# A change to a kernel

A Trainium2 kernel in Tile. Each change is traced through the code before it is run; then its result is given, and at the end why.

## The inputs

From the reference program:

~~~python
D_MODEL = 1024
BATCH = 1
SEQ = 256
DEPTH = 1
GRID_W = 64
N_MEM = 256
EPS = 1e-6
ATT_HEADS = 8
ATT_KV_HEADS = 2
ATT_HEAD_DIM = 64
ATT_WIDTH = ATT_HEADS * ATT_HEAD_DIM
KV_WIDTH = ATT_KV_HEADS * ATT_HEAD_DIM
ROPE_THETA = 10000.0
Q_BLOCK = 128
SGU_GROUPS = 4
SGU_WIDTH = 512
SGU_GROUP_CH = SGU_WIDTH // SGU_GROUPS
SGU_CHUNK = 128
IN_COLS = ATT_WIDTH + 2 * KV_WIDTH + 2 * SGU_WIDTH + 2 * D_MODEL
X_HEADS = 4
X_HEAD_DIM = 128
X_WIDTH = X_HEADS * X_HEAD_DIM
N_GROUPS = 4
EXPERTS_PER_GROUP = 4
N_EXPERTS = N_GROUPS * EXPERTS_PER_GROUP
TOP_K = 2
D_EXPERT = 512
DEPTH_2 = 2
N_MIXERS = 2
SB_HEADS = 16
SB_HEAD_DIM = D_MODEL // SB_HEADS
RET_HEADS = 8
RET_QK_DIM = D_MODEL // RET_HEADS
RET_V_DIM = 2 * RET_QK_DIM
RET_CHUNK = 128
ROPE_BASE = 10000.0
N_EXPERTS_2 = 16
EXPERTS_PER_GROUP_2 = N_EXPERTS_2 // N_GROUPS
D_EXPERT_2 = D_MODEL // 2
N_SB = (DEPTH_2 + 1) // 2
N_RET = DEPTH_2 // 2
DEEPNORM_ALPHA = (2 * DEPTH_2) ** 0.25
LN_EPS = 1e-5
def setup_inputs(seed=0):
    out = dict(first_inputs(seed))
    for name, value in second_inputs(seed + 1).items():
        if name != "x":
            out[name + "_2"] = value
    return out
def setup_inputs(seed=0):
    import zlib
    import numpy as np
    out = dict(_drawn_inputs(seed))
    spreads = {}
    factors = {'b_rg': 2.683, 'ret_gn_g_2': 8.0, 'router_b_2': 8.0}
    for name, (base, spread) in spreads.items():
        noise = np.random.default_rng([zlib.crc32(name.encode()), seed]).standard_normal(out[name].shape)
        drawn = base * np.exp(spread * noise) if base else spread * noise
        out[name] = __import__('jax').numpy.asarray(drawn.astype(out[name].dtype))
    for name, factor in factors.items():
        out[name] = (out[name] * factor).astype(out[name].dtype)
    return out
~~~

## The kernel

This version passes the check below. Parts that the changes do not touch are left out, as marked.

~~~python
from contextlib import ExitStack
import numpy as np
import concourse.bass as bass
from concourse import mybir
F32 = mybir.dt.float32
F32R = mybir.dt.float32r
I32 = mybir.dt.int32
AF = mybir.ActivationFunctionType
ALU = mybir.AluOpType
AX = mybir.AxisListType.X
PSUM = bass.MemoryType.PSUM
P = 128
D = 1024
EPS = 1e-6
LN_EPS = 1e-5
ALPHA = float((2 * 2) ** 0.25)
BIG = 1e30
XP, NX = 5, 4
DEPTH = 2
RING = 15
C_ID, C_TRI, C_NTRI, C_IOTA = 0, 128, 256, 384
C_SELA = 644
C_INVF = 645
C_COS, C_SIN = 646, 710
C_KEY16, C_KEY4 = 774, 790
C_ONE, C_NONE = 794, 795
C_SELW = 796
C_SELJ = 859
C_UNIT = 891
NCST = 907
V_GMIX, V_GCROSS, V_GMEM, V_GMOE = 0, 8, 16, 24
V_C, V_GN, V_BS = 32, 40, 56
V_ADAB = 60
V_WR1, V_WR2 = 124, 380
V_B1, V_B2 = 636, 637
V_GF = 638
V_LNG, V_LNB = 646, 678
NVEC = 710
R_GFINAL, R_LNG, R_LNB, R_ADAG, R_SGU, R_MISC = 0, 2, 10, 18, 26, 28
M_GQ, M_GK = 0, 64
class Stream:
    def __init__(self, k, units, look):
        self.k, self.units, self.look = k, units, look
        self.tiles, self.ready, self.done, self.end = [], {}, 0, None
        self.of = {w: [i for i, u in enumerate(units) if (u[1] == "a") == w] for w in (False, True)}
    def load(self):
        i = len(self.tiles)
        t = self.k.b8(f"w{i}")
        self.k.nc.sync.dma_start(t[:], self.units[i][0])
        self.tiles.append(t)
    def fill(self, n, end=None):
        while len(self.tiles) - self.done < n and len(self.tiles) < (end or len(self.units)):
            self.load()
    def pop(self, ada):
        i = self.of[ada].pop(0)
        while len(self.tiles) <= i:
            self.load()
        self.done += 1
        if self.look:
            self.fill(self.look, self.end)
        return i
    def raw(self, ada=False):
        i = self.pop(ada)
        t = self.tiles[i]
        self.tiles[i] = None
        return t[:].rearrange("p (a b) -> p a b", a=4)
    def _split(self, i, h):
        k = self.k
        w = self.tiles[i][:, h * 1024 : (h + 1) * 1024]
        if h:
            self.tiles[i] = None
        hl = k.b8(f"hl{i}", F32R)
        wh, wl = hl[:, 0:1024], hl[:, 1024:2048]
        k.nc.scalar.copy(wh, w)
        k.nc.vector.tensor_sub(wl, w, wh.bitcast(F32))
        self.ready[i, h] = hl
    def split_ahead(self, n, h0=0):
        for j, i in enumerate(self.of[False][: n + 1]):
            if i >= len(self.tiles) or self.units[i][1] == "m":
# ... lines 80 to 98 left out
class Kernel:
    def __init__(self, ctx, tc, ap, dbg=None, stop=None):
# ... lines 101 to 106 left out
        self.pc = mk("pc", 1)
        self.mmp = mk("mm", 4, space=PSUM)
        self.auxp = mk("aux", 4, space=PSUM)
        self.n = 0
    def nm(self, s):
        self.n += 1
        return f"{s}_{self.n}"
    def b8(self, name, dt=F32, shape=(P, 2048)):
        return self.p8.tile(list(shape), dt, tag="b8", name=self.nm(name))
    def b4(self, name, dt=F32, shape=(P, 1024)):
        return self.p4.tile(list(shape), dt, tag="b4", name=self.nm(name))
    def b2(self, name, dt=F32, shape=(P, 512)):
        return self.p2.tile(list(shape), dt, tag="b2", name=self.nm(name))
    def sm(self, name, shape, dt=F32, tag=None, bufs=None):
        w = int(np.prod(shape[1:]))
        w = 1 << (w - 1).bit_length()
        if tag is None:
            tag, bufs = f"s{w}", bufs or (12 if w <= 32 else 3)
        return self.ps_.tile(list(shape), dt, tag=tag, name=self.nm(name), bufs=bufs or 2)
    def keep(self, name, shape, dt=F32):
        return self.pc.tile(list(shape), dt, tag=name, name=name)
    def mm(self, name="mm"):
        return self.mmp.tile([P, 512], F32, tag="mm", name=self.nm(name))
    def aux(self, name="ax"):
        return self.auxp.tile([P, 512], F32, tag="ax", name=self.nm(name))
    def dump(self, name, ap):
        if self.dbg is not None and name in self.dbg:
            self.nc.gpsimd.dma_start(self.dbg[name], ap)
    def cst(self, a, n=1):
        return self.C[:, a : a + n]
# ... lines 137 to 142 left out
    def rsqrt(self, ms, n, name):
# ... lines 144 to 147 left out
        nc.scalar.activation(y[:], y[:], AF.Exp, scale=-0.5)
        nc.vector.tensor_mul(t[:], y[:], y[:])
        nc.vector.tensor_mul(t[:], t[:], ms)
        nc.vector.tensor_scalar(t[:], t[:], -0.5, 1.5, ALU.mult, ALU.add)
        nc.vector.tensor_mul(y[:], y[:], t[:])
        return y
    def stats(self, x, name, st=None):
        nc = self.nc
        if st is None:
# ... lines 157 to 166 left out
    def part_stats(self, x, st, t, n):
        self.nc.vector.bn_stats(st[:, 2 * t + n, :], x[:, t * D + n * 512 : t * D + (n + 1) * 512])
    def rms(self, x, name, st=None):
# ... lines 170 to 173 left out
        nc.vector.scalar_tensor_tensor(ms[:], ms[:], EPS, mv[:, :, 1], ALU.add, ALU.add)
        return self.rsqrt(ms[:], 2, name)
    def normed(self, x, name, st=None, out=None):
        nc = self.nc
        r = self.rms(x, name, st)
        xn = self.b8(name + "n") if out is None else out
        for t in range(2):
            nc.vector.tensor_scalar(xn[:, t * D : (t + 1) * D], x[:, t * D : (t + 1) * D], r[:, t : t + 1], None, ALU.mult)
        return xn
    def rowbc(self, out, r, c0, n):
        r, c0 = r + c0 // 512, c0 % 512
        self.nc.tensor.matmul(out, self.C[:32, C_ID + r : C_ID + r + 1].to_broadcast([32, P]), self.rows[:, c0 : c0 + n], start=True, stop=True)
    def trans(self, src, name, nk, scale=None, shift=None, parts=True, full=False):
        nc = self.nc
        H = L = Y = None
        if parts:
            H = self.b8(name + "H", F32R, (P, nk, 256)) if nk > 4 else self.b4(name + "H", F32R, (P, nk, 256))
            L = self.b8(name + "L", F32R, (P, nk, 256)) if nk > 4 else self.b4(name + "L", F32R, (P, nk, 256))
        if full:
            Y = self.b8(name + "Y", F32, (P, nk, 256))
        for k2 in range(0, nk, 2):
            ps = self.aux(name)
            for k in (k2, k2 + 1):
                for t in range(2):
                    o = (k - k2) * 256 + t * P
                    nc.tensor.transpose(ps[:, o : o + P], src(t, k), self.ident)
            for k in (k2, k2 + 1):
                pv = ps[:, (k - k2) * 256 : (k - k2 + 1) * 256]
                sc = 1.0 if scale is None else (scale if isinstance(scale, float) else scale(k))
                if full or shift is not None:
                    yt = None if full else self.b2(name + "y", F32, (P, 256))
                    y = Y[:, k, :] if full else yt[:]
                    if k % 2:
                        nc.vector.tensor_scalar(y, pv, sc, 0.0 if shift is None else shift(k), ALU.mult, ALU.add)
                    elif shift is None:
                        nc.scalar.activation(y, pv, AF.Copy, scale=sc)
                    else:
                        nc.scalar.activation(y, pv, AF.Identity, bias=shift(k), scale=sc)
                    if parts:
                        nc.scalar.copy(H[:, k, :], y)
                        nc.vector.tensor_sub(L[:, k, :], y, H[:, k, :].bitcast(F32))
                else:
                    nc.scalar.activation(H[:, k, :], pv, AF.Copy, scale=sc)
# ... lines 217 to 220 left out
        for _ in gen:
# ... lines 222 to 249 left out
        ps = [self.mm("dt") for _ in range(4)]
# ... lines 251 to 278 left out
        self.ident = self.cst(C_ID, P)
# ... lines 280 to 299 left out
        ps = self.aux(name)
# ... lines 301 to 306 left out
    def block1(self):
# ... lines 308 to 312 left out
        hH, hL, _ = self.T(lambda t, k: xn[:, t * D + k * P : t * D + (k + 1) * P], "h", 8, scale=lambda k: self.vec(V_GMIX + k))
# ... lines 314 to 348 left out
        for i, (h0, nh) in enumerate(((0, 8), (8, 2))):
            src = qk[:, :, h0 * 64 : (h0 + nh) * 64].rearrange("p t (h d) -> p t h d", d=64)
            dst = qr[:, :, h0 * 64 : (h0 + nh) * 64].rearrange("p t (h d) -> p t h d", d=64)
            for t in range(2):
                xe, xo = src[:, t, :, 0:32], src[:, t, :, 32:64]
# ... lines 354 to 428 left out
        sH, sL, _ = self.T(lambda t, k: yg[:, t * 512 + k * P : t * 512 + (k + 1) * P], "sg", 4)
# ... lines 430 to 441 left out
        gH, gL, _ = self.T(lambda t, k: mn[:, t * D + k * P : t * D + (k + 1) * P], "g", 8, scale=lambda k: self.vec(V_GMEM + k))
# ... lines 443 to 445 left out
        mH, mL, _ = self.T(lambda t, k: m[:, t * D + k * P : t * D + (k + 1) * P], "m", 8, scale=0.5)
# ... lines 447 to 467 left out
        cH, cL, _ = self.T(lambda t, k: xn[:, t * D + k * P : t * D + (k + 1) * P], "c", 8, scale=lambda k: self.vec(V_GCROSS + k))
# ... lines 469 to 559 left out
    def ada_post(self):
        nc = self.nc
        while self.ada_open:
# ... lines 563 to 583 left out
            else:
                pg = self.aux("adg")
# ... lines 586 to 589 left out
    def row_tile(self, r, add=0.0):
# ... lines 591 to 602 left out
        for _ in range(n):
# ... lines 604 to 612 left out
    def first_max(self, L, n, key, name):
# ... lines 614 to 616 left out
        oh = self.sm(name + "o", [P, 2, n])
# ... lines 618 to 623 left out
    def route(self, lg, first):
# ... lines 625 to 630 left out
        else:
            el = lg[:, :, 0:16]
            m = self.sm("lm", [P, 2])
            nc.vector.tensor_reduce(m[:], el, AX, ALU.max)
# ... lines 635 to 638 left out
            nc.vector.tensor_reduce(s[:], pr[:], AX, ALU.add)
# ... lines 640 to 647 left out
            nc.vector.tensor_reduce(gs[:].rearrange("p t g -> p (t g)"), sums[:], AX, ALU.max)
            goh, _ = self.first_max(gs[:], 4, key4, "g")
        off = self.sm("of", [P, 2, 4])
        nc.vector.tensor_scalar(off[:], goh[:], BIG, -BIG, ALU.mult, ALU.add)
        ml = self.sm("ml", [P, 2, 16])
        for t in range(2):
            e3 = el[:, t].rearrange("p (g e) -> p g e", e=4)
            m3 = ml[:, t].rearrange("p (g e) -> p g e", e=4)
            nc.vector.tensor_mul(m3, e3, goh[:, t].unsqueeze(2).to_broadcast([P, 4, 4]))
            nc.vector.tensor_add(m3, m3, off[:, t].unsqueeze(2).to_broadcast([P, 4, 4]))
        o1, m1 = self.first_max(ml[:], 16, key16, "e")
        nc.vector.scalar_tensor_tensor(ml[:], o1[:], -2 * BIG, ml[:], ALU.mult, ALU.add)
        o2, m2 = self.first_max(ml[:], 16, key16, "f")
        sel = self.sm("sl", [P, 2, 16], F32R)
        nc.vector.tensor_add(sel[:], o1[:], o2[:])
# ... lines 663 to 667 left out
        nc.vector.tensor_scalar(w1[:], w2[:], 1.0, None, ALU.add)
        nc.vector.reciprocal(w1[:], w1[:])
        if first:
# ... lines 671 to 674 left out
            nc.vector.tensor_reduce(gv[:], ge[:], AX, ALU.add)
# ... lines 676 to 678 left out
        cb = self.sm("cb", [P, 2, 16])
        tp = self.sm("ct", [P, 2, 16])
        nc.vector.tensor_mul(cb[:], o1[:], bc(w1, 16))
        nc.vector.tensor_mul(tp[:], o2[:], bc(w2, 16))
        nc.vector.tensor_add(cb[:], cb[:], tp[:])
        yield cb
    def moe(self, xs, sc_v, sh_v, first, x, units, split_done=None, hook=None, st=None, tail=0, nada=(0, 0)):
        nc, tc, S = self.nc, self.tc, self.S
        gate = None
        S.look = 0
# ... lines 689 to 691 left out
        _, _, Y = self.T(lambda t, k: xs[:, t * D + k * P : t * D + (k + 1) * P], "r", 8, scale=col(sc_v), shift=None if sh_v is None else col(sh_v), parts=False, full=True)
        self.ada_post()
        xh, xl = self.split_nat(xs, "xs")
        del xs
        v0, b0 = (V_WR1, V_B1) if first else (V_WR2, V_B2)
        ps, pl = self.aux("lp"), self.aux("lg")
        for r in range(2):
            for j in range(4):
                k = 4 * r + j
                nc.tensor.matmul(ps[32 * j : 32 * j + 32, :256], self.vec(v0 + 32 * k, 32), Y[:, k, :], start=(r == 0), stop=(r == 1), tile_position=(0, 32 * j))
        del Y
        part = self.b2("lpart", F32, (P, 256))
        nc.vector.tensor_scalar(part[:], ps[:, :256], self.vec(b0), None, ALU.add)
        for t in range(2):
            nc.tensor.matmul(pl[:, t * 32 : (t + 1) * 32], part[:, t * P : (t + 1) * P], self.cst(C_SELJ, 32), start=True, stop=True)
# ... lines 707 to 712 left out
        pp = self.aux("pos")
        tri, ones = self.tri[:, :P], self.tri[:, P:]
        for o, ms in ((0, ((tri, 0),)), (16, ((tri, 1), (ones, 0))), (32, ((ones, 0), (ones, 1)))):
            for i, (m, t) in enumerate(ms):
                nc.tensor.matmul(pp[:, o : o + 16], m, sel[:, t, :], start=(i == 0), stop=(i == len(ms) - 1))
        pm = self.sm("pm", [P, 2, 16], tag="pm")
        nc.vector.scalar_tensor_tensor(pm[:], pp[:, 0:32].rearrange("p (t e) -> p t e", t=2), 1.0, sel[:].bitcast(F32), ALU.add, ALU.mult)
        nc.vector.tensor_scalar(pm[:], pm[:], -1.0, None, ALU.add)
        def dispatch(O, xts, px):
            n = len(xts)
            m, w = 4 // n, P * n
            for k0 in range(0, 8, m):
                ps = px(k0 // m)
                for c in range(m):
                    k = k0 + c
                    q = ps[:, c * w : (c + 1) * w]
                    for t in range(2):
                        ww = slice(t * D + k * P, t * D + (k + 1) * P)
                        nc.tensor.matmul(q, xh[:, ww], O[:, t, :], start=(t == 0), stop=False)
                        nc.tensor.matmul(q, xl[:, ww], O[:, t, :], start=False, stop=(t == 1))
                for i, xt in enumerate(xts):
                    xo = xt[:, k0 : k0 + m, :]
                    ip = ps[:].rearrange("p (c s) -> p c s", c=m)[:, :, i * P : (i + 1) * P]
                    nc.vector.tensor_mul(xo, ip, sc_v[:, k0 : k0 + m].unsqueeze(2).to_broadcast([P, m, P]))
                    if sh_v is not None:
                        nc.gpsimd.tensor_add(xo, xo, sh_v[:, k0 : k0 + m].unsqueeze(2).to_broadcast([P, m, P]))
        def prod(out, lhs, ws, c, start, stop):
# ... lines 740 to 742 left out
            for e in range(2):
                nc.tensor.matmul(out[64 * e : 64 * e + 64, :], lhs[:, 64 * e : 64 * e + 64], ws[e][:, c, :], start=start, stop=stop, tile_position=(0, 64 * e))
        def times(xt, get, ps):
            for kh in range(2):
                ws = get()
                for c in range(4):
                    k = kh * 4 + c
                    prod(ps[:], xt[:, k, :], ws, c, k == 0, k == 7)
                del ws
        def hidden(hid, pu, hT, ps):
            nc.vector.tensor_mul(hid[:], hid[:], pu[:])
            for c in range(4):
                nc.tensor.transpose(ps[:, c * P : (c + 1) * P], hid[:, c * P : (c + 1) * P], self.ident)
            nc.scalar.copy(hT[:], ps[:])
        def back(O, o0, PT, ps):
            for t in range(2):
                nc.tensor.transpose(ps[:, t * P : (t + 1) * P], O[:, t, o0 : o0 + P].bitcast(F32), self.ident)
            nc.scalar.copy(PT[:], ps[:, :256])
        def down(hT, get, w, PT, B, last=False):
            for n in range(2):
                ws = get()
                py = B["py"][n]
                for c in range(4):
                    prod(py[:], hT[:, c * P : (c + 1) * P], ws, c, c == 0, c == 3)
                del ws
                yh, yl = B["yh"][n], B["yl"][n]
                if gate is None:
                    nc.scalar.activation(yh[:], py[:], AF.Copy, scale=w)
                    nc.vector.scalar_tensor_tensor(yl[:], py[:], w, yh[:].bitcast(F32), ALU.mult, ALU.subtract)
                else:
                    y = B["y"]
                    nc.vector.scalar_tensor_tensor(y[:], py[:], w, gate[:, n * 512 : (n + 1) * 512], ALU.mult, ALU.mult)
                    nc.scalar.copy(yh[:], y[:])
                    nc.vector.tensor_sub(yl[:], y[:], yh[:].bitcast(F32))
                for t in range(2):
                    pc = B["pc"]
                    nc.tensor.matmul(pc[:], PT[:, t * P : (t + 1) * P], yh[:], start=True, stop=False)
                    nc.tensor.matmul(pc[:], PT[:, t * P : (t + 1) * P], yl[:], start=False, stop=True)
                    a = x[:, t * D + n * 512 : t * D + (n + 1) * 512]
                    nc.vector.tensor_add(a, a, pc[:])
                    if last:
                        self.part_stats(x, st, t, n)
        def tiles():
            return {
                "py": [self.mm("py") for _ in range(2)], "pc": self.mm("pc"), "y": None if gate is None else self.b2("y"),
                "yh": [self.b2("yh", F32R) for _ in range(2)], "yl": [self.b2("yl", F32R) for _ in range(2)],
            }
        def pair_prep(p, cb):
            O = self.b2("O", F32R, (P, 2, 256))
            nc.vector.tensor_tensor(
                O[:].rearrange("p t (e s) -> p t e s", e=4), pm[:, :, 2 * p : 2 * p + 4].unsqueeze(3).to_broadcast([P, 2, 4, 64]),
                self.cst(C_IOTA, 64).unsqueeze(1).unsqueeze(1).to_broadcast([P, 2, 4, 64]), ALU.is_equal)
            xts = [self.b4("XT", F32, (P, 8, P)) for _ in range(2)]
            dispatch(O, xts, lambda k: self.aux("px"))
            return O, xts
        def slot_weights(p, O, cb):
            wsl, pw = self.sm("ws", [P, 2], tag="ws"), self.aux("pw")
            for i in range(2):
                for t in range(2):
                    nc.tensor.matmul(pw[:, i * 16 : (i + 1) * 16], O[:, t, i * P : (i + 1) * P].bitcast(F32), cb[:, t, :], start=(t == 0), stop=(t == 1))
            for i in range(2):
                c = i * 16 + 2 * (p + i)
                nc.vector.tensor_copy(wsl[:64, i : i + 1], pw[:64, c : c + 1])
                nc.vector.tensor_copy(wsl[64:, i : i + 1], pw[64:, c + 1 : c + 2])
            return wsl
        O, xts = pair_prep(0, None)
        cb = self.sm("cbk", [P, 2, 16], tag="cbk")
        nc.vector.tensor_copy(cb[:], next(r)[:])
# ... lines 811 to 825 stand in the diff
            nc.vector.tensor_scalar(oh[:], key[:], m[:, 0:1], None, ALU.is_equal)
            nc.vector.tensor_mul(key[:], oh[:], self.cst(C_UNIT, 16))
            nc.vector.tensor_reduce(m[:, 1:2], key[:], AX, ALU.add)
            nc.vector.tensor_copy(X["ui"][:], m[:, 1:2])
# ... lines 830 to 874 stand in the diff
        S.fill(RING, S.end)
        wsl = None
        for p in range(8):
            if p % 2 == 0:
                if p:
                    O, xts = pair_prep(p, cb)
                wsl = slot_weights(p, O, cb)
            pg, pu, hid, hT, PT = self.mm("pg"), self.mm("pu"), self.b2("hid"), self.b2("hT"), self.b2("PT", F32R, (P, 256))
            times(xts[p % 2], two, pg)
            nc.scalar.activation(hid[:], pg[:], AF.Silu)
            if p == 0 and split_done is not None:
                gate = split_done()
            if p == XP - 1:
                S.look = RING - NX
            times(xts[p % 2], two, pu)
            back(O, p % 2 * P, PT, self.aux("pP"))
            hidden(hid, pu, hT, self.aux("ph"))
            del pg, pu, hid
            if p == 7:
                del xh, xl
                if hook is not None:
                    hook()
            down(hT, two, wsl[:, p % 2 : p % 2 + 1], PT, tiles(), p == 7)
            del hT, PT
            if p == XP - 1:
                extras()
                S.look = RING
                S.fill(RING, S.end)
        S.end, S.look = None, 0
    def norm2(self, x, st, name):
# ... lines 905 to 907 left out
        nc.vector.tensor_scalar(va[:], mv[:, :, 1], LN_EPS, None, ALU.add)
        rs = self.rsqrt(va[:], 2, name)
        for t in range(2):
            o = x[:, t * D : (t + 1) * D]
            nc.vector.tensor_scalar(o, o, mv[:, t, 0:1], rs[:, t : t + 1], ALU.subtract, ALU.mult)
    def last_norm(self, x, st, g, b):
# ... lines 914 to 916 left out
        nc.vector.tensor_scalar(va[:], mv[:, :, 1], LN_EPS, None, ALU.add)
        rs = self.rsqrt(va[:], 2, "nl")
        off = self.sm("nlo", [P, 1])
        nc.vector.scalar_tensor_tensor(off[:], mv[:, 1, 0:1], -1.0, rs[:, 1:2], ALU.mult, ALU.mult)
        for t, n in ((1, 1), (0, 0), (0, 1), (1, 0)):
            c = slice(n * 512, (n + 1) * 512)
            o = x[:, t * D + n * 512 : t * D + (n + 1) * 512]
            if (t, n) == (1, 1):
                nc.scalar.activation(o, o, AF.Identity, bias=off[:], scale=rs[:, 1:2])
                nc.gpsimd.tensor_mul(o, o, g[:, c])
                nc.gpsimd.tensor_add(o, o, b[:, c])
            else:
                nc.vector.scalar_tensor_tensor(o, o, mv[:, t, 0:1], g[:, c], ALU.subtract, ALU.mult)
                nc.vector.scalar_tensor_tensor(o, o, rs[:, t : t + 1], b[:, c], ALU.mult, ALU.add)
            (nc.scalar if t else nc.sync).dma_start(self.ap["out"][t * P : (t + 1) * P, c], o)
    def affine(self, x, g, b, name):
        nc, pin = self.nc, self.tc.keep_in_program_order
        for t in range(2):
            o = x[:, t * D : (t + 1) * D]
            pin(nc.vector.scalar_tensor_tensor(o, o, ALPHA, g[:], ALU.mult, ALU.mult))
            if b is not None:
                pin(nc.vector.scalar_tensor_tensor(o, b[:], ALPHA, o, ALU.mult, ALU.add))
        self.dump(name, x[:])
    def residual(self, x, y, gate, t, n):
        nc = self.nc
        o = x[:, t * D + n * 512 : t * D + (n + 1) * 512]
        tmp = self.b2("rs")
        nc.vector.tensor_mul(tmp[:], y, gate[:, n * 512 : (n + 1) * 512])
        nc.vector.tensor_add(o, o, tmp[:])
    def stick(self, x, rows, gate):
        nc = self.nc
        tT = self.ada[0]
        hH, hL, _ = self.T(lambda t, k: x[:, t * D + k * P : t * D + (k + 1) * P], "b", 8, scale=lambda k: tT[:, 8 + k : 9 + k], shift=lambda k: tT[:, k : k + 1])
        self.ada_post()
        self.S.look = 7
        qT, kT, v = self.b8("qT", F32, (P, 8, 256)), self.b8("kT", F32, (P, 8, 256)), self.b8("v", F32, (P, 2, 1024))
        oH, oL = self.b8("oH", F32R, (P, 8, 256)), self.b8("oL", F32R, (P, 8, 256))
        def proj(i):
            def ev(dst, sc):
                def f(j, ps):
                    nc.scalar.activation(dst[:, i * 4 + j, :], ps, AF.Copy, scale=sc)
# ... lines 958 to 963 left out
        tri, ntri = self.cst(C_TRI, P), self.cst(C_NTRI, P)
        none_ = self.cst(C_NONE).to_broadcast([P, P])
        def zs(c):
            out = [self.aux("z0"), self.aux("z1")]
            for kt in range(2):
                q0 = kt * P
                for i in range(2):
                    r = slice(64 * i, 64 * i + 64)
                    o = out[i][:, 0:256] if kt == 0 else out[i][:, 256:384]
                    nc.tensor.matmul(o, kT[r, c, kt * P : (kt + 1) * P], qT[r, c, q0:256], start=(kt == 0), stop=(kt == 1), tile_position=(64 * i, 0))
            sps = []
            for z in out:
                e = self.b2("se", F32, (P, 384))
                nc.scalar.activation(e[:], z[:, :384], AF.Abs)
                nc.scalar.activation(e[:], e[:], AF.Exp, scale=-1.0)
                nc.scalar.activation(e[:], e[:], AF.Ln, bias=1.0)
                sp = self.b2("sp", F32, (P, 3, P))
                nc.vector.scalar_tensor_tensor(sp[:].rearrange("p a b -> p (a b)"), z[:, :384], 0.0, e[:], ALU.max, ALU.add)
                nc.gpsimd.tensor_mul(sp[:, 0::2, :], sp[:, 0::2, :], tri.unsqueeze(1).to_broadcast([P, 2, P]))
                sps.append(sp)
            return out, sps
        def rest(c, out, sps):
            az = []
            for z, sp in zip(out, sps):
# ... lines 988 to 991 left out
                a = self.b2("a", F32, (P, 3, P))
                nc.scalar.activation(a[:].rearrange("p a b -> p (a b)"), z[:, :384], AF.Exp)
                nc.gpsimd.affine_select(a[:, 0::2, :], a[:, 0::2, :], [[0, 2], [1, P]], ALU.is_gt, 0.0, base=0, channel_multiplier=-1)
                az.append(a)
            return az
        def pv(c, az):
            po = self.aux("so")
            for i in range(2):
                a = az[i][:].rearrange("p a b -> p (a b)")
                h = 2 * c + i
                r = slice(64 * i, 64 * i + 64)
                w0, w1 = v[:, 0, h * 64 : h * 64 + 64], v[:, 1, h * 64 : h * 64 + 64]
                nc.tensor.matmul(po[r, 0:128], w0, a[:, 0:128], start=True, stop=True, tile_position=(0, 64 * i))
                nc.tensor.matmul(po[r, 128:256], w0, a[:, 128:256], start=True, stop=False, tile_position=(0, 64 * i))
                nc.tensor.matmul(po[r, 128:256], w1, a[:, 256:384], start=False, stop=True, tile_position=(0, 64 * i))
            nc.scalar.copy(oH[:, c, :], po[:, :256])
            nc.vector.tensor_sub(oL[:, c, :], po[:, :256], oH[:, c, :].bitcast(F32))
        def attend(cs, step):
            prev = None
            for c in cs:
                zz = zs(c)
                step()
                if prev is not None:
# ... lines 1015 to 1022 left out
        attend(range(4), lambda: [next(fill, None) for _ in range(next(steps))])
# ... lines 1024 to 1028 left out
        ps = [[self.mm("dn") for _ in range(2)] for _ in range(2)]
        def ev_r(n):
            def f(t, ps):
                self.residual(x, ps[:], gate, t, n)
# ... lines 1033 to 1050 left out
        after = [self.row_tile(R_LNG), self.row_tile(R_LNB)]
        self.S.look = 11
# ... lines 1053 to 1088 left out
    def retain(self, x, rows):
        nc = self.nc
        tT = self.ada[2]
        hH, hL, _ = self.T(lambda t, k: x[:, t * D + k * P : t * D + (k + 1) * P], "e", 8, scale=lambda k: tT[:, 8 + k : 9 + k], shift=lambda k: tT[:, k : k + 1])
        self.ada_post()
        self.S.look = 5
# ... lines 1095 to 1098 left out
        o = [self.b8("o0"), self.b8("o1")]
        def ev_rot(dst, i):
            held = {}
            def f(j, ps):
                held[j] = ps
                if j % 2:
                    a, b = held.pop(j - 1), ps
                    t1, t2 = self.b2("t1", F32, (P, 256)), self.b2("t2", F32, (P, 256))
# ... lines 1107 to 1114 left out
        def proj(i):
            yield from self.denseT(hH, hL, 2, ev_rot(qT, i))
            yield from self.denseT(hH, hL, 2, ev_rot(kT, i))
            vv = self.b8("rv", F32, (P, 2, 1024))
            self.rv[i] = vv
            for n in range(2):
                def ev(t, ps, n=n):
                    nc.scalar.copy(vv[:, t, n * 512 : (n + 1) * 512], ps[:])
                yield from self.dense(hH, hL, 2, ev)
        self.rv = {}
        def sc(c, h0):
            out = [self.aux("r0"), self.aux("r1")]
            for kt in range(2):
                for ab in range(2):
                    for i in range(2):
                        r = slice(64 * i, 64 * i + 64)
                        q = out[i][:, 0:256] if kt == 0 else out[i][:, 256:384]
                        nc.tensor.matmul(q, kT[r, 2 * c + ab, kt * P : (kt + 1) * P], qT[r, 2 * c + ab, kt * P : 256], start=(ab == 0), stop=(ab == 1), tile_position=(64 * i, 0))
            pts = []
            for i in range(2):
                pt = self.b2("rp", F32, (P, 384))
# ... lines 1136 to 1139 left out
        def ov(h0, pts):
            for i in range(2):
                h = h0 + i
                vv = self.rv[h // 4]
                cs = slice((h % 4) * 256, (h % 4 + 1) * 256)
                po = self.aux("ro")
# ... lines 1146 to 1148 left out
                for t in range(2):
                    nc.scalar.copy(o[t][:, h * 256 : (h + 1) * 256], po[:, t * 256 : (t + 1) * 256])
        def attend(i, step):
            prev = None
            for c in (2 * i, 2 * i + 1):
                pts = sc(c, 2 * c)
                step()
                if prev is not None:
# ... lines 1157 to 1164 left out
        def s1():
            for _ in range(3):
# ... lines 1167 to 1169 left out
        def gates():
            for n in range(4):
                def ev(t, ps, n=n):
                    sg = self.b2("sg")
                    nc.scalar.activation(sg[:], ps[:], AF.Silu)
# ... lines 1175 to 1177 left out
        def group_norm(hs):
# ... lines 1179 to 1186 left out
            nc.vector.tensor_scalar(va[:], mv[:, :, 1], LN_EPS, None, ALU.add)
            rs = self.rsqrt(va[:], 2 * n, "grs")
            for a, h in enumerate(hs):
                for t in range(2):
                    q = o[t][:, h * 256 : (h + 1) * 256]
                    nc.vector.tensor_scalar(q, q, mv[:, 2 * a + t, 0:1], rs[:, 2 * a + t : 2 * a + t + 1], ALU.subtract, ALU.mult)
# ... lines 1193 to 1195 left out
        attend(1, lambda: [next(fill, None) for _ in range(1)])
# ... lines 1197 to 1201 left out
        gate, g2, b2 = self.gate_row(2), self.row_tile(R_LNG + 4), self.row_tile(R_LNB + 4)
        TH, TL = [], []
        for b in range(2):
            H, L, _ = self.T(lambda t, k: o[t][:, b * D + k * P : b * D + (k + 1) * P], "q", 8, scale=lambda k: self.vec(V_GN + b * 8 + k))
# ... lines 1206 to 1209 left out
        class Cat:
            def __init__(self, ts):
                self.ts = ts
            def __getitem__(self, key):
                a, k, b = key
                return self.ts[k // 8][a, k % 8, b]
        st = self.new_stats("n2")
        def ev_r(n):
            def f(t, ps):
                self.residual(x, ps[:], gate, t, n)
# ... lines 1220 to 1224 left out
        return st, [g2, b2]
    def run(self):
# ... lines 1227 to 1231 left out
        self.S = Stream(self, plan, 6)
# ... lines 1233 to 1240 left out
        self.moe(self.normed(x, "xm", sx), self.vec(V_GMOE, 8), None, True, x, ap["e1"], hook=rows1, st=st, tail=6, nada=(4, 4))
# ... lines 1242 to 1251 left out
                self.affine(x, g, b, f"x_mix{i}")
                g = b = None
                if i == 0:
                    self.tabs = self.angles()
                return self.gate_row(2 * i + 1)
            def rows2():
                held["r"] = [self.row_tile(R_LNG + 4 * i + 2), self.row_tile(R_LNB + 4 * i + 2)]
            st = self.new_stats("xe")
            self.moe(x, self.ada[2 * i + 1][:, 8:16], self.ada[2 * i + 1][:, 0:8], False, x, ap[f"e{2 + i}"], split_done=done, hook=rows2, st=st, tail=0 if i else 8, nada=(4, 0 if i else 4))
            self.lnexp()
            if i == 0:
                self.ada_step(4)
                self.norm2(x, st, "n1")
                st, (g, b) = self.retain(x, held.pop("r"))
        self.last_norm(x, st, *held.pop("r"))
def _dense_units(W):
    K, N = W.shape
    return W.reshape(K // 512, 4, P, N // 512, 512).transpose(3, 0, 2, 1, 4).reshape(-1, P, 2048)
def _expert_units(G, U, Dn):
    def gu(W):
        return W.reshape(8, 2, 2, 4, P, 512).transpose(0, 2, 1, 4, 3, 5).reshape(8, 4, P, 2048)
    d = Dn.reshape(8, 2, 4, P, 2, 512).transpose(0, 4, 1, 3, 2, 5).reshape(8, 4, P, 2048)
    return np.concatenate([gu(G), gu(U), d], axis=1).reshape(96, P, 2048)
def _col(v):
    return v.reshape(-1, P).T
def constants():
    c = np.zeros((P, NCST), np.float32)
    i = np.arange(P)
    c[:, C_ID : C_ID + P] = np.eye(P)
    c[:, C_TRI : C_TRI + P] = i[:, None] < i[None, :]
    c[:, C_NTRI : C_NTRI + P] = -(i[:, None] >= i[None, :]).astype(np.float32)
    c[:, C_IOTA : C_IOTA + 128] = np.arange(128)
    c[:, C_SELJ : C_SELJ + 32] = i[:, None] % 32 == np.arange(32)
    c[:, C_UNIT : C_UNIT + 16] = np.arange(16) // 2 * 12 + np.arange(16) % 2
    c[0::32, C_SELA] = 1.0
    c[0::32, C_SELW + 31] = 1.0
    inv = 1.0 / (10000.0 ** (np.arange(0, P, 2, dtype=np.float32) / np.float32(P)))
    c[:, C_INVF] = np.tile(inv.astype(np.float32), 2)
    rows = 256 // 64
    rid = np.repeat(np.arange(rows), 64).astype(np.float32)
    cid = np.tile(np.arange(64), rows).astype(np.float32)
    fr = (10000.0 ** (-np.arange(16, dtype=np.float32) / 16)).astype(np.float32)
    ang = np.concatenate([rid[:, None] * fr, cid[:, None] * fr], axis=-1).astype(np.float32)
    for t in range(2):
        c[:, C_COS + 32 * t : C_COS + 32 * t + 32] = np.cos(ang[t * P : (t + 1) * P].astype(np.float64))
        c[:, C_SIN + 32 * t : C_SIN + 32 * t + 32] = np.sin(ang[t * P : (t + 1) * P].astype(np.float64))
    c[:, C_KEY16 : C_KEY16 + 16] = 16 - np.arange(16)
    c[:, C_KEY4 : C_KEY4 + 4] = 4 - np.arange(4)
    c[:, C_ONE] = 1.0
    c[:, C_NONE] = -1.0
    lg = np.log(1.0 - np.exp2(-5.0 - np.arange(8)))
    d = np.arange(256)[None, :] - i[:, None]
    dec = np.where(d[:, None, :] >= 0, np.exp(np.maximum(d, 0)[:, None, :] * lg[None, :, None]), 0.0) * P ** -0.5
    return c, np.ascontiguousarray(dec.astype(np.float32).reshape(P, 2048))
def layout(a):
    f = lambda n: np.asarray(a[n])
    cst, decay = constants()
    perm = np.concatenate([np.arange(0, 64, 2), np.arange(1, 64, 2)])
    W = f("w_in")[0]
    heads = [0, 4, 1, 5, 2, 6, 3, 7]
    qc = np.concatenate([h * 64 + perm for h in heads])
    kc = 512 + np.concatenate([h * 64 + perm for h in range(2)])
    vc = np.arange(640, 768)
    kv = W[:, np.concatenate([kc, vc])].reshape(8, P, 256).transpose(1, 0, 2).reshape(1, P, 2048)
    ckv = f("w_ckv")[0]
    ao = f("w_att_out")[0].reshape(8, 64, D)[heads].reshape(512, D)
    d1 = np.concatenate([
        kv, _dense_units(W[:, qc]), _dense_units(W[:, 768:]),
# ... lines 1320 to 1325 left out
    s2 = np.concatenate([_dense_units(sb[:, o + 512 * i : o + 512 * i + 512]) for i in range(2) for o in (0, D, 2 * D)] + [_dense_units(f("sb_w_out_2")[0])[[0, 2, 1, 3]]])
    rw = f("ret_w_in_2")[0]
    rp = np.concatenate([np.concatenate([h * P + 64 * ab + np.arange(64) for h in (2 * c, 2 * c + 1)]) for c in range(4) for ab in range(2)])
    rq, rk, rv, rg = rw[:, :D][:, rp], rw[:, D : 2 * D][:, rp], rw[:, 2 * D : 4 * D], rw[:, 4 * D :]
    s3 = np.concatenate([_dense_units(m) for i in range(2) for m in (rq[:, 512 * i : 512 * i + 512], rk[:, 512 * i : 512 * i + 512], rv[:, D * i : D * i + D])] + [_dense_units(rg), _dense_units(f("ret_w_out_2")[0])])
    ins = {
        "x": f("x")[0], "mem": f("mem")[0], "cst": cst, "decay": decay,
# ... lines 1333 to 1343 left out
    ab = f("ada_b_2").reshape(4, 3 * D)
    for i in range(4):
        vec[:, V_ADAB + 16 * i : V_ADAB + 16 * i + 16] = _col(ab[i, : 2 * D])
# ... lines 1347 to 1352 left out
    for o, n in ((V_LNG, "ln_g_2"), (V_LNB, "ln_b_2")):
        vec[:, o : o + 32] = _col(f(n).reshape(4 * D))
# ... lines 1355 to 1360 left out
    rows[R_ADAG : R_ADAG + 8] = ab[:, 2 * D :].reshape(8, 512)
# ... lines 1362 to 1366 left out
def order():
    plan, pos = [], {}
    def take(name, n, kind="d"):
        p = pos.get(name, 0)
# ... lines 1371 to 1402 left out
def kernel(**inputs):
# ... lines 1404 to 1409 left out
    ap["out"] = nc.dram_tensor("out", (256, D), F32, kind="ExternalOutput").ap()
# ... lines 1411 to 1414 left out
    return r.results[0]["out"].reshape(1, 256, D)
~~~

## The check

Each version is built for the chip and then run in the instruction-level simulator with its race detector on. The run must end, and the outputs must be finite and agree with the reference within bounds. A version can fail by a data race, a semaphore race, a deadlock, NaN or inf, wrong values, a read of memory that it has not written, or a refusal by the build. The simulator fills memory that was never written with NaN and refuses most reads of bytes that still belong to an earlier tile. Tile gives a tile its slot at its first write; tiles of one tag take their slots in the order in which the code first writes them, while other ready work may be reordered; a deadlock over slots is found when the kernel is built.

## Change 1, to the kernel above

~~~diff
--- before.py
+++ after.py
@@ -811,15 +811,16 @@
         self.tables("silu_and_others")
         self.ada_post()
         need, base = self.sm("need", [P, 16], tag="need"), self.sm("base", [P, 16], tag="base")
-        t0, tot, ci = self.sm("nd", [P, 16]), self.sm("nt", [P, 1]), self.sm("ci", [P, 1], I32, tag="ci")
+        tot, ci = self.sm("nt", [P, 1]), self.sm("ci", [P, 1], I32, tag="ci")
         nc.vector.tensor_scalar(need[:], pp[:, 32:48], 64.5, None, ALU.is_gt)
-        nc.vector.tensor_scalar(t0[:], pp[:, 32:48], 192.5, None, ALU.is_gt)
-        nc.vector.tensor_add(need[:], need[:], t0[:])
+        for i in range(1, 6):
+            nc.vector.scalar_tensor_tensor(need[:], pp[:, 32:48], 64.5 + 32 * i, need[:], ALU.is_gt, ALU.add)
         nc.vector.tensor_reduce(tot[:], need[:], AX, ALU.add)
         nc.vector.tensor_copy(ci[:], tot[:])
         nc.vector.tensor_scalar(base[:], need[:], 0.0, 64.0, ALU.mult, ALU.add)
-        def extra(X):
-            key, oh, m = X["k"], X["oh"], X["m"]
+        X = dict(k=self.sm("xk", [P, 16], tag="xk"), oh=self.sm("xo", [P, 16], tag="xo"), m=self.sm("xm", [P, 8], tag="xm"), ui=self.sm("xu", [P, 1], I32, tag="xu"), q=self.sm("xq", [P, 2, 16], tag="xq"))
+        def select():
+            key, oh, m, q = X["k"], X["oh"], X["m"], X["q"]
             nc.vector.tensor_scalar(key[:], need[:], 0.5, None, ALU.is_gt)
             nc.vector.tensor_mul(key[:], key[:], self.cst(C_KEY16, 16))
             nc.vector.tensor_reduce(m[:, 0:1], key[:], AX, ALU.max)
@@ -830,45 +831,89 @@
             nc.vector.tensor_mul(key[:], oh[:], base[:])
             nc.vector.tensor_reduce(m[:, 2:3], key[:], AX, ALU.add)
             o2 = oh[:].unsqueeze(1).to_broadcast([P, 2, 16])
-            nc.vector.tensor_mul(X["q"][:], pm[:], o2)
-            nc.vector.tensor_reduce(m[:, 4:6], X["q"][:], AX, ALU.add)
+            nc.vector.tensor_mul(q[:], pm[:], o2)
+            nc.vector.tensor_reduce(m[:, 4:6], q[:], AX, ALU.add)
             nc.vector.tensor_scalar(m[:, 4:6], m[:, 4:6], m[:, 2:3], None, ALU.subtract)
-            nc.vector.tensor_mul(X["q"][:], cb[:], o2)
-            nc.vector.tensor_reduce(m[:, 6:8], X["q"][:], AX, ALU.add)
+            nc.vector.tensor_mul(q[:], cb[:], o2)
+            nc.vector.tensor_reduce(m[:, 6:8], q[:], AX, ALU.add)
             nc.vector.tensor_sub(need[:], need[:], oh[:])
-            nc.vector.scalar_tensor_tensor(base[:], oh[:], 128.0, base[:], ALU.mult, ALU.add)
+            nc.vector.scalar_tensor_tensor(base[:], oh[:], 32.0, base[:], ALU.mult, ALU.add)
+        def extra():
+            m, W, xt, O = X["m"], X["W"], X["xt"], X["O"]
             u = nc.values_load(X["ui"][0:1, 0:1], engines=[mybir.EngineType.SP], min_val=0, max_val=85)
-            W = X["W"]
             loads = iter(range(6))
             def get():
                 i = next(loads)
                 w = W[i % len(W)]
                 nc.sync.dma_start(w[:], units[2 * i :][bass.ds(u, 1)].rearrange("a p c -> p (a c)"))
-                return (w[:].rearrange("p (a b) -> p a b", a=4),)
-            O, xt = X["O"], X["xt"]
-            nc.vector.tensor_tensor(O[:], m[:, 4:6].unsqueeze(2).to_broadcast([P, 2, P]), self.cst(C_IOTA, P).unsqueeze(1).to_broadcast([P, 2, P]), ALU.is_equal)
-            dispatch(O, [xt], lambda k: X["px"][k])
-            pw = X["px"][0]
+                return w[:].rearrange("p (a b) -> p a b", a=4)
             for t in range(2):
-                nc.tensor.matmul(pw[:, 0:1], O[:, t, :].bitcast(F32), m[:, 6 + t : 7 + t], start=(t == 0), stop=(t == 1))
+                nc.vector.tensor_tensor(O[:, t], m[:, 4 + t : 5 + t].unsqueeze(2).to_broadcast([P, 4, 32]), self.cst(C_IOTA, 32).unsqueeze(1).to_broadcast([P, 4, 32]), ALU.is_equal)
+            of = [O[:, t].rearrange("p g s -> p (g s)") for t in range(2)]
+            px, pw, pg, pu, py = X["px"], X["pw"], X["pg"], X["pu"], X["py"]
+            for k in range(8):
+                q = px[:, k * 32 : (k + 1) * 32]
+                for t in range(2):
+                    ww = slice(t * D + k * P, t * D + (k + 1) * P)
+                    nc.tensor.matmul(q, xh[:, ww], O[:, t, 0, :], start=(t == 0), stop=False)
+                    nc.tensor.matmul(q, xl[:, ww], O[:, t, 0, :], start=False, stop=(t == 1))
+            nc.vector.tensor_mul(xt[:], px[:, :256].rearrange("p (c s) -> p c s", c=8), sc_v.unsqueeze(2).to_broadcast([P, 8, 32]))
+            if sh_v is not None:
+                nc.vector.tensor_add(xt[:], xt[:], sh_v.unsqueeze(2).to_broadcast([P, 8, 32]))
+            for t in range(2):
+                nc.tensor.matmul(pw[:, 0:1], of[t].bitcast(F32), m[:, 6 + t : 7 + t], start=(t == 0), stop=(t == 1))
             nc.vector.tensor_copy(m[:, 3:4], pw[:, 0:1])
-            times(xt, get, X["pg"])
-            nc.scalar.activation(X["hid"][:], X["pg"][:], AF.Silu)
-            times(xt, get, X["pg"])
-            hidden(X["hid"], X["pg"], X["hT"], X["px"][1])
-            back(O, 0, X["PT"], X["px"][0])
-            down(X["hT"], get, m[:, 3:4], X["PT"], X)
+            for ps in (pg, pu):
+                for kh in range(2):
+                    w = get()
+                    for c in range(4):
+                        k = kh * 4 + c
+                        for j in range(4):
+                            nc.tensor.matmul(ps[32 * j : 32 * j + 32, :P], xt[:, k, :], w[:, c, j * P : (j + 1) * P], start=(k == 0), stop=(k == 7), tile_position=(0, 32 * j))
+            hid, hT, PT, y, yh, yl = X["hid"], X["hT"], X["PT"], X["y"], X["yh"], X["yl"]
+            nc.scalar.activation(hid[:], pg[:, :P], AF.Silu)
+            for t in range(2):
+                nc.tensor.transpose(pw[:, 128 * t : 128 * t + 128], of[t].bitcast(F32), self.ident)
+            nc.scalar.copy(PT[:], pw[:, :256])
+            nc.vector.tensor_mul(hid[:], hid[:], pu[:, :P])
+            nc.tensor.transpose(px[:, :P], hid[:], self.ident)
+            nc.scalar.copy(hT[:], px[:, :P])
+            ds = [get(), get()]
+            for c in range(4):
+                for i in range(4):
+                    nc.tensor.matmul(py[32 * i : 32 * i + 32, :256], hT[:, 32 * c : 32 * c + 32], ds[i // 2][:, c, i % 2 * 256 : i % 2 * 256 + 256], start=(c == 0), stop=(c == 3), tile_position=(0, 32 * i))
+            if gate is None:
+                nc.vector.tensor_scalar(y[:], py[:, :256], m[:, 3:4], None, ALU.mult)
+            else:
+                for i in range(4):
+                    r = slice(32 * i, 32 * i + 32)
+                    nc.vector.scalar_tensor_tensor(y[r], py[r, :256], m[r, 3:4], gate[r, i * 256 : i * 256 + 256], ALU.mult, ALU.mult)
+            nc.scalar.copy(yh[:], y[:])
+            nc.vector.tensor_sub(yl[:], y[:], yh[:].bitcast(F32))
+            for t in range(2):
+                for n in range(2):
+                    pc = (pg, pu, px, pw)[2 * t + n]
+                    for i in (2 * n, 2 * n + 1):
+                        r = slice(32 * i, 32 * i + 32)
+                        o = pc[:, i % 2 * 256 : i % 2 * 256 + 256]
+                        nc.tensor.matmul(o, PT[r, t * P : (t + 1) * P], yh[r], start=True, stop=False, tile_position=(32 * i, 0))
+                        nc.tensor.matmul(o, PT[r, t * P : (t + 1) * P], yl[r], start=False, stop=True, tile_position=(32 * i, 0))
+                    a = x[:, t * D + n * 512 : t * D + (n + 1) * 512]
+                    nc.vector.tensor_add(a, a, pc[:])
         def extras():
-            X = dict(
-                tiles(), k=self.sm("xk", [P, 16]), oh=self.sm("xo", [P, 16]), m=self.sm("xm", [P, 8]), ui=self.sm("xu", [P, 1], I32),
-                q=self.sm("xq", [P, 2, 16]), O=self.b2("Ox", F32R, (P, 2, P)), xt=self.b4("XTx", F32, (P, 8, P)),
-                px=[self.aux("px") for _ in range(2)], pg=self.mm("pg"), hid=self.b2("hid"), hT=self.b2("hT"),
-                PT=self.b2("PT", F32R, (P, 256)), W=[self.b8("wx") for _ in range(NX)])
-            more = nc.values_load(ci[0:1, 0:1], min_val=0, max_val=7)
+            X.update(
+                O=self.b2("Ox", F32R, (P, 2, 4, 32)), xt=self.b2("XTx", F32, (P, 8, 32)), px=self.aux("px"), pw=self.aux("pw"), pg=self.mm("pg"), pu=self.mm("pu"),
+                py=self.mm("py"), hid=self.b2("hid", F32, (P, P)), hT=self.b2("hT", F32, (P, P)), PT=self.b2("PT", F32R, (P, 256)), y=self.b2("y", F32, (P, 256)),
+                yh=self.b2("yh", F32R, (P, 256)), yl=self.b2("yl", F32R, (P, 256)), W=[self.b8("wx") for _ in range(NX)])
+            more = nc.values_load(ci[0:1, 0:1], min_val=0, max_val=12)
             with ExitStack() as inner:
-                for n in range(7):
+                for n in range(12):
                     inner.enter_context(tc.If(more > n))
-                    extra(X)
+                    extra()
+                    if n < 11:
+                        select()
+            X.clear()
+        select()
         two = lambda: (S.raw(), S.raw())
         S.end = S.of[False][95] + 1 + tail
         S.look = RING
~~~

### Trace

1. The diff, hunk by hunk.
- Hunk 1a: `t0` goes. `need` becomes a sum of six thresholds, 64.5 + 32·i for i = 0..5, read from PSUM `pp[:, 32:48]`.
- Hunk 1b: `X` is built early with five small tiles under their own tags (`xk`, `xo`, `xm`, `xu`, `xq`). The selection half of `extra` becomes `select()`.
- Hunk 2a: `base` steps by 32 instead of 128.
- Hunk 2b: `extra()` is rewritten for 32 slots. `O` is [P,2,4,32], `xt` is [P,8,32], and PSUM `px`, `pw` (aux) and `pg`, `pu`, `py` (mm) are used with column and row tile positions.
- Hunk 2c: `extras()` has 12 nested `tc.If` blocks, with `select()` after each `extra()` but the last. One `select()` runs outside, before the pair loop.

2. The pass count. An expert with count n needs ceil((n−64)/32) passes, and count 256 gives 6, which matches the thresholds 64.5 to 224.5. Top-2 over 256 tokens gives 512 assignments. Two experts at 256 need 12 passes. Three experts at about 171 need 4+4+4 = 12, and four at 128 need 8. So `max_val=12` and `range(12)` cover the worst case.

3. `select()` order. The first call writes `xk`, `xo`, `xm` columns 0–2 and 4–7, `xu` and `xq` before any `extra()` reads them. `m[:, 3:4]` is written inside `extra()` before its use. `ci` is copied from `tot` before `need` is decremented.
With `need` all zero, `key` is 0, the maximum is 0 and `oh` is all ones. `ui` is then out of range, but the block that would load it is skipped because `more > n` is false. Block n uses the selection made at the end of block n−1, so the count lines up.
For tokens not routed to the expert, `pm` is −1, so `m[:, 4:6]` is −1 − base and matches no iota value.

4. Slots. In `extras()` the mm tag holds `pg`, `pu` and `py`, three of 4 slots. The aux tag holds `px` and `pw`, two of 4. The b2 tag holds eight tiles. The old dict held `y`, two `yh`, two `yl`, `O`, `hid`, `hT` and `PT`, which is nine. The pool sizes are in lines left out. Demand does not rise, and `xt` at [P,8,32] fp32 is 1 KiB, inside a b2 slot.

5. Dispatch into `px`. For k = 0, columns 0:32 take four matmuls, and only the first has `start`. For k = 7, columns 224:256 do the same. Each group closes before the next opens, and a new `start` clears only bits, so the earlier data stay for the `tensor_mul` into `xt`. All of these are full 128-row matmuls in program order.

6. Slot weights. `of[t]` is [128 tokens, 128] with the one-hot repeated four times, so `pw[:, 0:1]` gives partition 32g+s the weight of slot s. It is copied to `m[:, 3:4]` before the transposes overwrite `pw[:, :256]`. `PT[32g+s, token]` is then the same matrix in all four quadrants.

7. Gate and up products. `ps[32j:32j+32, :P]` with `tile_position=(0, 32*j)` opens four groups in one bank, interleaved over k. Does the `start` of j = 1 clear the bits of j = 0? The Trainium skill, PSUM — Partial Sum Buffer, states that the zero region is the bank times the quadrants written, and that groups in different quadrants are independent. Each j has its own quadrant, so the sums survive. `hid[32j+s, h]` holds hidden unit 128j+h of slot s.

8. Down product. The transpose gives `hT[h, 32j+s]`, so `hT[:, 32c:32c+32]` is chunk c for the 32 slots, and it pairs with `ds[..][:, c, ...]`. Output quarter i takes unit `i // 2`, columns `i % 2 * 256`, which is model columns 256i to 256i+256. That matches `gate[r, i*256 : i*256+256]`.
Loads 4 and 5 go to `W[0]` and `W[1]` after the gate matmuls have read them, and Tile tracks that write-after-read. In the gated `scalar_tensor_tensor`, `y[r]`, `py[r]`, `m[r, 3:4]` and `gate[r]` all start at partition 32i, with one PSUM tensor input. The arithmetic and operands are sound.

9. Combine. `pc = (pg, pu, px, pw)[2 * t + n]` is one bank per (t, n). Inside, `for i in (2 * n, 2 * n + 1)` issues matmuls with `tile_position=(32 * i, 0)` into `pc[:, i % 2 * 256 : ...]`, all 128 output partitions.
- t=0, n=0: bank `pg`. Row tile 0 writes columns 0:256 twice, then row tile 32 writes columns 256:512 twice.
- t=0, n=1: bank `pu`. Row tiles 64 and 96.
- t=1, n=1: bank `pw`. Row tiles 64 and 96 again.

Do two row tiles write one bank at once? The neighbours on TensorE are the `yl` matmul of row tile 2n and the `yh` matmul of row tile 2n+1, back to back. Their inputs `PT`, `yh` and `yl` are each written whole beforehand, so no data wait falls between the two.
The Trainium skill, TensorE: Matmul & The Clock Gate, states that matmuls on distinct row groups run concurrently, starting a few nanoseconds apart. The PSUM page states that different row tiles may not access one bank at the same time, and that two such writes into one bank × quadrant raise the collision at 4 or more columns. Here each write is 256 columns over all four quadrants.
Tile gives two TensorE instructions queue order only, which does not separate row tiles. The passing `zs` and `sc` give row tiles 0 and 64 separate tiles, `z0`/`z1` and `r0`/`r1`. The new code puts them in one tile with no semaphore between them. This is a PSUM bank conflict.

10. Is the block reached? It runs only if some expert's count exceeds 64. The mean is 512/16 = 32. The inputs scale `b_rg` by 2.683 and `router_b_2` by 8.0. Across three `moe` calls an overflow is very likely. The router lines that fix the counts are partly left out.

11. Remaining places. The new float32r matmuls have a 32-wide moving operand in the dispatch and 32-row tiles in the combine. On whether the build refuses those shapes, the Trainium skill does not say. The tiles written before the `If` chain and rewritten inside it are tracked by Tile like any other. The five new tags add well under 2 KiB per partition.

12. Weighing. Counts, selection, accumulation flags and index arithmetic close. A build refusal over the float32r row-tiled matmuls is possible but rests on no printed rule. The fault that the printed lines show is step 9: two row tiles write one PSUM bank with nothing between them, on every executed pass of `extra()`. The forecast is that the first overflow pass is stopped at the combine into `pg`, as a bank conflict.

Verdict before the run: it fails with a data race (chance of passing: 14 in 100).

### Result

The version failed with a data race.

~~~text
PsumBankConflict: PSUM bank conflict (core 0): PE WRITE(pg_1129_8033) and the earlier PE WRITE(pg_1129_8033) both use PSUM bank 0, partitions 0-31, and nothing orders them: the earlier instruction is PE instruction #3219 and engine PE is only synchronized with PE instructions through #3214. PSUM collision: two Tensor Engine matmuls from different row tiles (stationary operands at SBUF partitions 0 and 32, tiling mode 32x128) write the same PSUM bank quadrant (partitions 0-127 and 0-127) without ordering. The PE array runs different row tiles of one tiling mode concurrently; on trn2 this is NRT error 1004 (PSUM_COLLISION) at 4 or more fp32 columns per matmul and silently wrong sums at 1-2 columns.
Prior Instruction I-8210 :  PE Matmult wait:S[DVE_49]>=1150 out=[dt.float32@pg_1129_8033_set:[[512, 128], [1, 256]]] in=[dt.float32r@yl_1137_8041_set:[[256, 32], [1, 256]], dt.float32r@PT_1134_8038_set:[[256, 32], [1, 128]]] start_tensor_calc=False stop_tensor_calc=True tile_size=(32, 128) tile_position=(0, 0) 
Current Instruction I-8211 :  PE Matmult out=[dt.float32@pg_1129_8033_set+256:[[512, 128], [1, 256]]] in=[dt.float32r@yh_1136_8040_set+8192:[[256, 32], [1, 256]], dt.float32r@PT_1134_8038_set+8192:[[256, 32], [1, 128]]] start_tensor_calc=True stop_tensor_calc=False tile_size=(32, 128) tile_position=(32, 0) 
~~~

## Trying a fix

Step 9 found this fault. I-8210 is the `yl` matmul at `tile_position=(0, 0)` into `pg_1129_8033`, I-8211 the `yh` matmul at `(32, 0)` into its columns from 256; PE is synchronized only through #3214, before #3219. Each row tile needs its own bank.

~~~diff
--- before.py
+++ after.py
@@ -891,14 +891,13 @@
             nc.scalar.copy(yh[:], y[:])
             nc.vector.tensor_sub(yl[:], y[:], yh[:].bitcast(F32))
-            for t in range(2):
-                for n in range(2):
-                    pc = (pg, pu, px, pw)[2 * t + n]
-                    for i in (2 * n, 2 * n + 1):
-                        r = slice(32 * i, 32 * i + 32)
-                        o = pc[:, i % 2 * 256 : i % 2 * 256 + 256]
-                        nc.tensor.matmul(o, PT[r, t * P : (t + 1) * P], yh[r], start=True, stop=False, tile_position=(32 * i, 0))
-                        nc.tensor.matmul(o, PT[r, t * P : (t + 1) * P], yl[r], start=False, stop=True, tile_position=(32 * i, 0))
-                    a = x[:, t * D + n * 512 : t * D + (n + 1) * 512]
-                    nc.vector.tensor_add(a, a, pc[:])
+            for i, pc in enumerate((pg, pu, px, pw)):
+                r = slice(32 * i, 32 * i + 32)
+                for t in range(2):
+                    o = pc[:, t * 256 : (t + 1) * 256]
+                    nc.tensor.matmul(o, PT[r, t * P : (t + 1) * P], yh[r], start=True, stop=False, tile_position=(32 * i, 0))
+                    nc.tensor.matmul(o, PT[r, t * P : (t + 1) * P], yl[r], start=False, stop=True, tile_position=(32 * i, 0))
+                for t in range(2):
+                    a = x[:, t * D + i * 256 : t * D + (i + 1) * 256]
+                    nc.vector.tensor_add(a, a, pc[:, t * 256 : (t + 1) * 256])
         def extras():
             X.update(
~~~

Bank i now takes only row tile 32i, with `t` choosing its half, so queue order suffices inside each bank. The second `start` follows a closed group and leaves its data alone. Model columns 256i to 256i+256 still receive quarter i. No tile is added; each pass makes eight 256-column adds instead of four of 512. The main remaining risk is a fault in later passes or in the gated path, which the first stop hid. Chance of passing: 85 in 100.

The patched version passed the check.

The pass confirms that `extra()`, in the blocks that the check's inputs reach, runs to correct values with one bank per row tile in the combine; the patched version was not run on a chip. The patch cures the fault and keeps 32 slots and 12 blocks. It gives up only the 512-column adds. "Bank i now takes only row tile 32i" holds within the combine: all four banks earlier take full-row matmuls or transposes. "Each row tile needs its own bank" names one cure: a wait on the earlier row tile's last matmul would also order the writes. No other printed place puts two row tiles into one PSUM tile.

## Why change 1 failed

The rule that decides the case is the one that step 9 takes from the PSUM page: different row tiles cannot use one bank at once, and software must order them. Before the change `down` multiplied `PT[:, t * P : (t + 1) * P]` by `yh[:]` and `yl[:]` over all 128 rows with no row tile, so queue order was enough.

A run on a chip would be at risk whenever an expert's count exceeds 64.

The trace in hindsight. Step 9 decided it and named the bank and the pair. Step 4's "which is nine" holds only with a gate; `"y": None if gate is None` makes it eight in the first `moe` call, equal to the new eight. Step 4 rested on left-out pool sizes, and step 10 on a guess about routing. The first run settles both: the kernel built and `extra()` was reached. The refusal that step 11 left open did not occur, since float32r 32-row matmuls are the ones the message reports. The patched version passed, so no second fault lay behind the first in this check.

To carry over. When a change adds matmuls with different row positions in `tile_position`, list the PSUM bank and output partitions of each pair that no wait separates. Disjoint columns of one tile do not separate row tiles that write the same partitions. Cures are a PSUM tile for each, a wait or an explicit drain between their matmuls, or a product that uses the full array.
